# A change to a kernel

A Trainium2 kernel in Tile. Each change is traced through the code before it is run; then its result is given, and at the end why.

## The inputs

From the reference program:

~~~python
D_MODEL = 1024
BATCH = 1
SEQ = 128
DEPTH = 2
DEC_BATCH = 1
DEC_SEQ = 1024
PAST_LEN = 128
GRID_W = 64
POS_BASE = 10000.0
EPS = 1e-6
D_FF = 4 * D_MODEL
MIX_WIDTH = D_MODEL
N_MOD = 6
S5_CH = 3 * MIX_WIDTH // 4
S5_GROUP = 16
S5_GROUPS = S5_CH // S5_GROUP
S5_STATE = 64
DT_MIN = 1e-3
DT_MAX = 1e-1
FNET_CH = MIX_WIDTH - S5_CH
FNET_GROUPS = 4
FNET_GW = FNET_CH // FNET_GROUPS
POOL_WINDOWS = (2, 4, 8, 16)
POOL_GROUPS = len(POOL_WINDOWS)
POOL_CH = MIX_WIDTH // 2
POOL_GW = POOL_CH // POOL_GROUPS
GMLP_CH = MIX_WIDTH - POOL_CH
GMLP_HEADS = 4
GMLP_HD = GMLP_CH // GMLP_HEADS
GMLP_CHUNK = 128
kernel_name = "hybrid_s5_fnet_pool_gmlp_diffusion_step"
F32 = jnp.float32
~~~

The reference program's inputs, by name, type and shape:

~~~text
x_prompt: float32 [1, 128, 1024]
x_sample: float32 [1, 1024, 1024]
state_l0_s5_re: float32 [1, 2, 48, 64]
state_l0_s5_im: float32 [1, 2, 48, 64]
c: float32 [1, 1024]
c_ctx: float32 [1024]
l0_w_mod: float32 [1024, 6144]
l0_b_mod: float32 [6144]
l0_g_mix_pre: float32 [1024]
l0_g_mix_post: float32 [1024]
l0_g_ff_pre: float32 [1024]
l0_g_ff_post: float32 [1024]
l0_w_ff1: float32 [1024, 4096]
l0_w_ff2: float32 [4096, 1024]
l0_w_in: float32 [1024, 1024]
l0_w_out: float32 [1024, 1024]
l0_s5_lambda_re: float32 [2, 48, 64]
l0_s5_lambda_im: float32 [2, 48, 64]
l0_s5_log_dt: float32 [2, 48]
l0_s5_b_re: float32 [2, 48, 64, 16]
l0_s5_b_im: float32 [2, 48, 64, 16]
l0_s5_c_re: float32 [2, 48, 16, 64]
l0_s5_c_im: float32 [2, 48, 16, 64]
l0_s5_d: float32 [768]
l0_s5_w_glu: float32 [768, 768]
l0_s5_b_glu: float32 [768]
l0_fnet_w: float32 [4, 64, 64]
l0_fnet_b: float32 [4, 64]
l1_w_mod: float32 [1024, 6144]
l1_b_mod: float32 [6144]
l1_g_mix_pre: float32 [1024]
l1_g_mix_post: float32 [1024]
l1_g_ff_pre: float32 [1024]
l1_g_ff_post: float32 [1024]
l1_w_ff1: float32 [1024, 4096]
l1_w_ff2: float32 [4096, 1024]
l1_w_in: float32 [1024, 1536]
l1_w_out: float32 [1024, 1024]
l1_pool_w: float32 [4, 128, 128]
l1_pool_scale: float32 [512]
l1_gmlp_ln_g: float32 [512]
l1_gmlp_ln_b: float32 [512]
l1_gmlp_ws: float32 [4, 128, 128]
l1_gmlp_bs: float32 [4, 128]
~~~

## The kernel

This version passes the check below. Parts that the changes do not touch are left out, as marked.

~~~python
import math
from contextlib import ExitStack
import numpy as np
import concourse.bass as bass
import concourse.tile as tile
from concourse import mybir
F32 = mybir.dt.float32
FR = mybir.dt.float32r
I32 = mybir.dt.int32
BF16 = mybir.dt.bfloat16
AF = mybir.ActivationFunctionType
ALU = mybir.AluOpType
PSUM = bass.MemoryType.PSUM
D = 1024
NT = 9
EPS = 1e-6
G = 384
# ... lines 18 to 20 left out
NQ = 48
# ... lines 22 to 27 left out
TB = 3
# ... lines 29 to 33 left out
        self.K, self.names, self.n = K, names, 0
    def tile(self, shape, dtype, name=None, tag=None, bufs=None):
        self.n += 1
        return slot(self.K, self.names[(self.n - 1) % len(self.names)], shape, dtype, name)
def slot(K, n, shape, dtype=F32, name=None):
    return K.slab.tile(shape, dtype, name=name or n, tag=n)
class Acts:
    def __init__(self, K):
        self.K, self.t = K, {}
# ... lines 43 to 48 left out
def stage_tile(K, name="st"):
    return K.wst.tile([128, 8 * YC], F32, name=name, tag="st")
SLAB = [f"A{n}" for n in range(16)] + [f"W{n}" for n in range(8)] + [f"R{n}" for n in range(8)] + ["Y0", "Y1", "T"]
def ap_of(t, off, dims):
    return bass.AP(tensor=t.tensor, offset=t.offset + off, ap=[list(t.ap[0])] + [list(d) for d in dims])
def load_unit(K, src, n=1024, tags=("wh", "wl")):
    nc = K.nc
    st = stage_tile(K)
    nc.sync.dma_start(st[:, :n], src)
    wh = K.whp.tile([128, 1024], FR, name="wh", tag=tags[0])
    wl = K.wlp.tile([128, 1024], FR, name="wl", tag=tags[1])
# ... lines 60 to 62 left out
def mm3(nc, ps, sh, sl, mh, ml, start, stop, shared=False):
    nc.tensor.matmul(ps, sh, mh, start=start, stop=False, skip_group_check=shared)
    nc.tensor.matmul(ps, sh, ml, start=False, stop=False, skip_group_check=shared)
    nc.tensor.matmul(ps, sl, mh, start=False, stop=stop, skip_group_check=shared)
def bank(K, name, tags=None):
    tags = tags or K.bank_tags
    tag, bufs = tags[K.turn % len(tags)]
    K.turn += 1
    return K.psum.tile([128, 512], F32, name=name, tag=tag, bufs=bufs)
def mod_chunk(K, layer, ch):
    nc = K.nc
    ps = K.psum.tile([128, 512], F32, name="pmod", tag=K.mod_tag, bufs=2)
    sts = []
    for h in range(4):
        pool, tag = K.mod_pools[K.mod_turn % len(K.mod_pools)]
        K.mod_turn += 1
        st = stage_tile(K, "mst") if tag == "st" else pool.tile([128, 1024], F32, name="mst", tag=tag)
        nc.sync.dma_start(st[:, :1024], K.A[f"w_mod{layer}"][ch, :, h])
        sts.append((h, st))
        if len(sts) < K.mod_gather:
            continue
        for m, st in sts[::-1]:
            for k in range(2):
                kb = 2 * m + k
                j = kb % 4
                nc.tensor.matmul(ps[32 * j:32 * j + 32, :], K.csil[:, kb, :], st[:, 512 * k:512 * k + 512],
                                 start=kb < 4, stop=kb >= 4, skip_group_check=True)
# ... lines 90 to 93 left out
def mod_cols(K, layer, piece, post, plus, half, out):
    nc = K.nc
    mrow = mod_chunk(K, layer, 2 * piece + half)
# ... lines 97 to 99 left out
    bias = K.vec[layer]["b_mod"][:, 8 * piece + 4 * half:8 * piece + 4 * half + 4]
    nc.vector.tensor_reduce(out, ap_of(pc, 0, [(128, 4), (1, 2), (32, 4)]), axis=mybir.AxisListType.X, op=ALU.add)
    nc.vector.tensor_tensor(out, out, bias[:, :, None].to_broadcast([128, 4, 2]), op=ALU.add)
    if post is not None:
        nc.vector.scalar_tensor_tensor(out, out, plus, post[:, 4 * half:4 * half + 4, None].to_broadcast([128, 4, 2]),
                                       op0=ALU.add, op1=ALU.mult)
def mod_gate(K, layer, piece, post, half, dst):
# ... lines 107 to 109 left out
    mod_cols(K, layer, piece, post, 0.0, half, g)
# ... lines 111 to 113 left out
    nc.sync.dma_start(dst[:, 512 * half:512 * half + 512].rearrange("s (k n) -> k s n", n=128), row[:8, :128])
def mod_jobs(K, wanted):
    jobs = []
    for layer, name, piece, what in wanted:
        if name[0] == "g":
            out = K.tc.dram_tile([2, D], F32, name=f"gate{layer}_{piece}")
        else:
            out = K.const.tile([128, 8, 2], F32, name=f"mc{layer}_{piece}")
        K.mod[layer][name] = out
        post = K.vec[layer][what] if what else None
        for half in range(2):
            if name[0] == "g":
                jobs.append(lambda a=(K, layer, piece, post, half, out): mod_gate(*a))
            else:
                o = out[:, 4 * half:4 * half + 4]
                jobs.append(lambda a=(K, layer, piece, post, 1.0, half, o): mod_cols(*a))
    return jobs
def rms_scales(K, ys):
    nc, v = K.nc, K.nc.vector
    n = len(ys)
# ... lines 134 to 148 stand in the diff
def act_tiles(K, g):
    if K.actp is None:
        return K.made.group(g)
    ts = [K.actp.tile([128, 8, G], FR, name=n, tag=n) for n in ("ah", "al")]
    return [[t[:, kb] for kb in range(8)] for t in ts]
def transpose_group(K, g, xn, scale, shift, diag=None):
    nc = K.nc
    ah, al = act_tiles(K, g)
    for kb in range(8):
        ps = bank(K, "ptr", K.side_tags)
        for i in range(3):
            x = xn[i][:, 128 * kb:128 * kb + 128]
# ... lines 161 to 165 left out
        tmp = K.small.tile([128, G], F32, name="tmp", tag="tmp", bufs=TB)
        for lo, hi, s in group_streams(g):
            nc.scalar.activation(tmp[:, lo:hi], ps[:, lo:hi], AF.Identity, scale=scale[:, kb, s:s + 1],
                                 bias=shift[:, kb, s:s + 1])
        if kb % 8 in AHA:
            nc.scalar.activation(ah[kb], tmp, AF.Copy)
        else:
            nc.vector.tensor_copy(ah[kb], tmp)
        nc.vector.tensor_tensor(al[kb], tmp, ah[kb].bitcast(F32), op=ALU.subtract)
    return ah, al
def mm_cm(K, g, act, w, ps, kbs=range(8)):
    ah, al = act
    wh, wl = w
    for kb in kbs:
        s = slice(128 * kb, 128 * kb + 128)
        mm3(K.nc, ps[:, :G], wh[:, s], wl[:, s], ah[kb], al[kb], kb == 0, kb == 7)
def mm_tm(K, i, act, w, ps):
    ah, al = act
    c = slice(128 * i, 128 * i + 128)
    for kb in range(8):
        wh, wl = w[kb // 2]
        s = slice(512 * (kb % 2), 512 * (kb % 2) + 512)
        K.nc.tensor.matmul(ps, ah[kb][:, c], wh[:, s], start=kb == 0, stop=False)
        K.nc.tensor.matmul(ps, ah[kb][:, c], wl[:, s], start=False, stop=False)
        K.nc.tensor.matmul(ps, al[kb][:, c], wh[:, s], start=False, stop=kb == 7)
def build(tc, A):
    nc = tc.nc
    K = Ctx()
    K.tc, K.nc, K.A = tc, nc, A
    K.actp = None
    K.turn = K.mod_turn = 0
    K.mod_gather = 1
    with ExitStack() as top:
        K.const = top.enter_context(tc.tile_pool(name="const", bufs=1))
        K.small = top.enter_context(tc.tile_pool(name="small", bufs=2))
        vec = K.const.tile([128, A["vec"].shape[1]], F32, name="vec")
        nc.sync.dma_start(vec, A["vec"])
        cst = K.const.tile([128, A["cst"].shape[1]], F32, name="cst")
        nc.sync.dma_start(cst, A["cst"])
        K.ident = cst[:, 0:128]
        K.delta = cst[:, 128:144]
        K.cst = cst
        K.vec = []
        o = 16
        for layer in range(2):
            d = {}
            for name, n in VEC[layer]:
                d[name] = vec[:, o:o + n]
                o += n
            K.vec.append(d)
        csil = K.const.tile([128, 8, 32], F32, name="csil")
# ... lines 217 to 222 stand in the diff
        K.whp = top.enter_context(tc.tile_pool(name="whp", bufs=4, reuse_waits="tile"))
        K.wlp = top.enter_context(tc.tile_pool(name="wlp", bufs=4, reuse_waits="tile"))
        K.mod = [{}, {}]
        gd, yd = layer0_scan(K)
        K.psum = top.enter_context(tc.tile_pool(name="psum", bufs=1, space=PSUM, reuse_waits="tile"))
        K.bank_tags, K.side_tags = [("s0", 1), ("s1", 1), ("s2", 1)], [("t", 2)]
        K.actp = None
        K.slab = top.enter_context(tc.tile_pool(name="slab", bufs=1, reuse_waits="tile"))
        for n in SLAB:
            slot(K, n, [128, 1152], F32, "spare")
        slot(K, "E", [128, D], F32, "spare")
        mix = glu(K, gd, yd)
        for layer in range(2):
            xq = mixer_out(K, layer, mix)
            hd, hp = ff_up(K, layer, xq, K.late if layer == 0 else ())
# ... lines 238 to 240 left out
def layer0_scan(K):
    tc, nc, A = K.tc, K.nc, K.A
    v = nc.vector
    with ExitStack() as ph:
        K.bank_tags, K.side_tags = [("m", 2), ("y", 2)], [("e", 2)]
        modp = ph.enter_context(tc.tile_pool(name="modp", bufs=2))
        K.mod_row = lambda: modp.tile([128, 512], F32, name="mrow", tag="mrow")
        K.mod_tag = "m"
        K.mod_pools = [(K.whp, "wh"), (K.wlp, "wl")]
# ... lines 250 to 254 left out
        with ExitStack() as pa:
            K.psum = pa.enter_context(tc.tile_pool(name="psum_z", bufs=1, space=PSUM, reuse_waits="tile"))
# ... lines 257 to 259 left out
            with tc.tile_pool(name="io", bufs=1, reuse_waits="tile") as io:
                with tc.tile_pool(name="preptmp", bufs=1, side="right") as tmp:
                    s5_params(K, prep, tmp)
                    xsv = A["x_sample"].rearrange("(c s) d -> s c d", s=8)
                    xsd = K.xs.rearrange("(c s) d -> s c d", s=8)
                    def xtile(t):
                        return io.tile([128, D], F32, name=f"x{t}", tag=f"x{t % 6}")
                    for t in range(3, 6):
                        io.tile([128, D], F32, name="spare", tag=f"x{t}")
# ... lines 269 to 274 left out
                    def load(g):
                        for t in range(3 * g, 3 * g + 3):
                            if g:
                                xn.append(xtile(t))
# ... lines 279 to 282 left out
                    posr = tmp.tile([128, 512], F32, name="posr")
                    def normed(g):
                        if g == 0:
                            pp = bank(K, "ppos", [("p", 2)])
                            nc.tensor.matmul(pp, tab[:, 512:640], tab[:, 0:512], start=True, stop=True)
                            nc.scalar.activation(posr, pp, AF.Copy)
                        for t in range(3 * g, 3 * g + 3):
                            if t == 8:
                                continue
                            x = xn[t]
                            pp = bank(K, "ppos", [("p", 2)])
                            nc.tensor.matmul(pp, tab[:, 640 + 128 * t:768 + 128 * t], tab[:, 0:512],
                                             start=True, stop=True)
                            v.tensor_tensor(x[:, 512:], x[:, 512:], pp, op=ALU.add)
                            v.tensor_tensor(x[:, :512], x[:, :512], posr, op=ALU.add)
                        for i, r in enumerate(rms_scales(K, xn[3 * g:3 * g + 3])):
                            K.last_diag = v.tensor_scalar(diag[3 * g + i], K.ident, r, None, op0=ALU.mult)
                    order = ExitStack()
                    order.enter_context(tc.manual_schedule(engines={nc.sync.engine}))
                    load(0)
                    normed(0)
                    jobs = mod_jobs(K, ((0, "sc1", 1, "g_mix_pre"), (0, "sh1", 0, None)))
                    K.mod_pools = [(K.wst, "st")] * 3 + [(io, f"x{t}") for t in range(3, 6)]
                    for half in range(2):
                        jobs[half]()
                        jobs[2 + half]()
                    K.mod_pools = [(K.whp, "wh"), (K.wlp, "wl")]
                    first = [6, 7, 0, 1]
# ... lines 311 to 335 left out
            S = K.S5
# ... lines 337 to 347 left out
            with tc.tile_pool(name="zt", bufs=2, side="right", reuse_waits="tile") as ztp:
# ... lines 349 to 386 left out
        K.psum = ph.enter_context(tc.tile_pool(name="psum_s", bufs=1, space=PSUM, reuse_waits="tile"))
        fn_scope = ph.enter_context(ExitStack())
        fp = fn_scope.enter_context(tc.tile_pool(name="fn", bufs=1, reuse_waits="tile"))
        with tc.tile_pool(name="s5", bufs=1, side="right", reuse_waits="tile") as s5:
# ... lines 391 to 424 left out
def fnet_jobs(K, fp, zbs, yd):
    nc, A = K.nc, K.A
# ... lines 427 to 437 left out
        ps = K.psum.tile([128, 512], F32, name="pab", tag="e", bufs=2)
# ... lines 439 to 442 left out
    def step(par, n):
        i = 2 * n + 1 - par
        if n == 0:
            for b in range(2):
                acc[b] = K.psum.tile([128, 512], F32, name=f"pacc{b}", tag="m", bufs=2)
        tab = K.whp.tile([128, 1024], FR, name="wh", tag="wh")
        st = stage_tile(K)[:, :1024]
        nc.sync.dma_start(st, A["dft_s"][i])
        nc.scalar.activation(tab, st, AF.Copy)
        ps = channels(i)
        ah = fp.tile([128, 512], FR, name="fah", tag="fah", bufs=1)
        al = fp.tile([128, 512], FR, name="fal", tag="fal", bufs=1)
        nc.scalar.activation(ah, ps, AF.Copy)
        v.tensor_tensor(al, ps, ah.bitcast(F32), op=ALU.subtract)
        for cs in range(2):
            cols = slice(256 * cs, 256 * cs + 256)
            th, tl = tab[:, 0:512][:, cols], tab[:, 512:1024][:, cols]
            for b in range(2):
                o = slice(256 * b + 128 * cs, 256 * b + 128 * cs + 128)
                mm3(nc, acc[b][:, cols], ah[:, o], al[:, o], th, tl, n == 0 and cs == 0, n == 3, True)
                if par == 0 and cs == 0:
                    for x in (ah, al):
                        nc.tensor.matmul(acc[b][:, 511:512], x[:, o].bitcast(F32), sign[:, (7 - i) // 2 % 2:(7 - i) // 2 % 2 + 1],
                                         start=False, stop=False, skip_group_check=True)
        if n < 3:
            return
        for b in range(2):
            raw = fp.tile([128, 512], F32, name="fraw", tag="fal", bufs=1)
            nc.scalar.activation(raw, acc[b], AF.Copy)
            if par == 0:
                even[b] = pm = fp.tile([128, 512], F32, name=f"fe{b}")
            else:
                pm = fp.tile([128, 512], F32, name="fo", tag="fah", bufs=1)
            sine = raw[:, 256:511]
            v.tensor_tensor(pm[:, 1:256], raw[:, 1:256], sine, op=ALU.add)
            v.tensor_tensor(pm[:, 257:512], raw[:, 1:256], sine, op=ALU.subtract)
            nc.scalar.activation(ap_of(pm, 0, [(256, 2)]), ap_of(raw, 0, [(511, 2)]), AF.Copy)
            if par == 0:
                continue
            ev = even[b]
            for h, (op, rop) in enumerate(((ALU.add, ALU.subtract), (ALU.subtract, ALU.add))):
                y = fp.tile([128, 512], F32, name="fy", tag="fy", bufs=1)
                v.tensor_tensor(y[:, 0:257], ev[:, 0:257], pm[:, 0:257], op=op)
                v.tensor_tensor(y[:, 511:256:-1], ev[:, 257:512], pm[:, 257:512], op=rop)
                nc.sync.dma_start(yd[b, :, 512 * h:512 * h + 512], y)
    def prompt():
        ps = channels(8)
# ... lines 490 to 507 left out
def glu(K, gd, yd):
    tc, nc, A = K.tc, K.nc, K.A
    v = nc.vector
    made = Acts(K)
    acts = [made.group(g) for g in range(3)]
    if True:
        where = Slots(K, *(f"R{n}" for n in range(8)), "Y0", "Y1", "T", "W7")
        gh, gl = [], []
        for g in range(3):
            for out, name in ((gh, "gh"), (gl, "gl")):
                parts = [where.tile([128, 3, G], FR, name) for _ in range(2)]
                out.append([parts[b // 3][:, b % 3] for b in range(6)])
        misc = slot(K, "E", [128, D], F32, "misc")
        ggs = slot(K, "W6", [128, 2, G], F32, "gg")
        for b in range(6):
            gt = stage_tile(K, "gt")
            nc.sync.dma_start(gt, gd[b])
            for g in range(3):
                for c0, view in nat(gt, g):
                    n = 8 * view.shape[1]
# ... lines 528 to 533 left out
        for b in range(2):
            yb = stage_tile(K, "gt")
            nc.sync.dma_start(yb[:, :1152], yd[b])
            for g in range(3):
                ps = bank(K, "pf", K.side_tags)
                nc.tensor.matmul(ps[:, :G], fw[:, b], yb[:, G * g:G * g + G], start=True, stop=True)
                bias = K.vec[0]["fnet_b"][:, b:b + 1]
                tmp = K.small.tile([128, G], F32, name="tmp", tag="tmp", bufs=TB)
                ah, al = acts[g]
                nc.scalar.activation(ah[6 + b], ps[:, :G], AF.Identity, bias=bias)
                v.tensor_scalar(tmp, ps[:, :G], bias, None, op0=ALU.add)
                v.tensor_tensor(al[6 + b], tmp, ah[6 + b].bitcast(F32), op=ALU.subtract)
        for o in range(6):
            wh, wl = load_unit(K, A["w_glu"][o], 768)
            for g in range(3):
                ps = bank(K, "pg")
                for kb in range(6):
                    s = slice(128 * kb, 128 * kb + 128)
                    mm3(nc, ps[:, :G], wh[:, s], wl[:, s], gh[g][kb], gl[g][kb], kb == 0, kb == 5)
                k = (3 * o + g) % 2
                sig = misc[:, G * k:G * k + G]
                nc.scalar.activation(sig, ps[:, :G], AF.Sigmoid, bias=K.vec[0]["b_glu"][:, o:o + 1])
# ... lines 556 to 558 left out
                ah, al = acts[g]
                nc.scalar.activation(ah[o], gg, AF.Copy)
                v.tensor_tensor(al[o], gg, ah[o].bitcast(F32), op=ALU.subtract)
    return acts
def norm_load(K, layer, which, s, t):
    gate = K.mod[layer]["gt1" if which == 0 else "gt2"]
    K.nc.sync.dma_start(t, gate[s:s + 1, :].to_broadcast([128, D]))
    return t
def add_normed(K, layer, which, gt, tiles, ys):
    nc, A = K.nc, K.A
    v = nc.vector
    last = layer == 1 and which == 1
    rs = [r for y in ys for r in rms_scales(K, [y])] if last else rms_scales(K, ys)
    xts = []
    for t, y in zip(tiles, ys):
        xt = stage_tile(K, "xr")[:, :D]
        xts.append(xt)
        if t == 8:
            nc.sync.dma_start(xt, A["x_prompt"] if layer == 0 and which == 0 else K.xpd)
        else:
            nc.sync.dma_start(xt, K.xs[128 * t:128 * t + 128, :])
        v.tensor_tensor(y, y, gt[int(t == 8)], op=ALU.mult)
    for t, y, xt, r in zip(tiles, ys, xts, rs):
        if last:
            out = A["out_p"] if t == 8 else A["out_s"][128 * t:128 * t + 128, :]
        else:
            out = K.xpd if t == 8 else K.xs[128 * t:128 * t + 128, :]
        v.scalar_tensor_tensor(y, y, r, xt, op0=ALU.mult, op1=ALU.add)
        nc.sync.dma_start(out, y)
    if last:
# ... lines 589 to 650 stand in the diff
    w = [[load_unit(K, A[f"w_out{layer}"][0, n]) for n in range(4)], []]
    whp, wlp = K.whp, K.wlp
    K.whp = K.wlp = Slots(K, *(f"W{n}" for n in range(8)))
    for n in range(4):
# ... lines 655 to 674 stand in the diff
    v = nc.vector
    hd = [tc.dram_tile([4, 128, 7, 512], F32, name=f"hd{layer}_{c}") for c in range(4)]
    hp = [tc.dram_tile([128, 8, 2, 2, 32], F32, name=f"hp{layer}_{c}") for c in range(4)]
    hp2, hs = Slots(K, "W3", "W4", "W5"), Slots(K, "R4", "R6")
    K.mod_row = lambda: hs.tile([128, 512], F32, "mrow")
    K.mod_tag = "t"
    K.mod_pools = [(Slots(K, "E"), "mst"), (K.wst, "st")]
    K.mod_gather = 2
    def pair(p):
        raw = []
        for n in range(2):
            st = stage_tile(K)
            nc.sync.dma_start(st[:, :1024], A[f"w_ff1_{layer}"][2 * p + n])
            raw += [st[:, 0:512], st[:, 512:1024]]
        a11, a12, a21, a22 = raw
        ps = {x: K.psum.tile([128, 2, 512], F32, name=f"pu{x}", tag=f"s{(k + p) % 3}", bufs=1)
              for k, x in enumerate("ABC")}
        ca, cb = slot(K, "W6", [128, 2, 2, 288], F32, "c"), slot(K, "W7", [128, 1152], F32, "c")
        u, u7 = cb[:, 576:1088], stage_tile(K, "u")[:, :512]
        w, half = {}, [None]
        def split(i, x):
            if half[0] is None:
                half[0] = [pl.tile([128, 1024], FR, name=n, tag=n) for pl, n in ((K.whp, "wh"), (K.wlp, "wl"))]
                w[i] = [t[:, :512] for t in half[0]]
            else:
                w[i] = [t[:, 512:] for t in half[0]]
                half[0] = None
            wh, wl = w[i]
            nc.scalar.activation(wh, x, AF.Copy)
            v.tensor_tensor(wl, x, wh.bitcast(F32), op=ALU.subtract)
        def weights(i):
            if i == 1:
                split(1, a11)
            elif i == 2:
                split(2, a12)
            elif i == 6:
                v.tensor_tensor(u, a21, a22, op=ALU.add)
                split(5, u)
                v.tensor_tensor(u, u, a11, op=ALU.add)
                split(6, u)
            elif i == 7:
                v.tensor_tensor(u7, a11, a21, op=ALU.add)
                split(7, u7)
            elif i == 3:
                v.tensor_tensor(u, u, a12, op=ALU.add)
                split(3, u)
            elif i == 4:
                split(4, a22)
        def product(x, i, start, js):
            if i not in w:
                weights(i)
            wh, wl = w[i]
            for j in js:
                h, l = xq[j][i]
                for kb in range(4):
                    s = slice(128 * kb, 128 * kb + 128)
                    mm3(nc, ps[x][:, j, :288], wh[:, s], wl[:, s], h[:, kb], l[:, kb], start and kb == 0, kb == 3, True)
# ... lines 732 to 734 left out
        def store_prompt(n, half, h):
            nc.sync.dma_start(hp[c][:, 2 * q + n, :, half], h[:, :, 256:288])
# ... lines 737 to 739 left out
        for ks in ((11, 22), (12, 21)):
            x = hp2.tile([128, 2, 2, 288], F32, "h")
            hh.update({k: x[:, n] for n, k in enumerate(ks)})
        def run(js):
            g = slice(js[0], js[-1] + 1)
            part = lambda x: ps[x][:, g, :288]
            def copied(x, k):
                nc.scalar.activation(cs[k][:, g], part(x), AF.Copy)
            def hidden(k, x, c):
                h = hh[k][:, g]
                v.tensor_tensor(h, part(x), cs[c][:, g], op=ALU.subtract)
                v.scalar_tensor_tensor(h, h, 0.0, h, op0=ALU.max, op1=ALU.mult)
            product("A", 1, True, js)
# ... lines 753 to 762 stand in the diff
            hidden(12, "C", 2)
            product("A", 4, False, js)
            h = hh[21][:, g]
            nc.scalar.activation(h, part("A"), AF.Relu)
            nc.scalar.activation(h, h, AF.Square)
        for js in ((0,), (1,)) if p == 0 else ((0, 1),):
            run(js)
        h11, h22, h12, h21 = (hh[k] for k in (11, 22, 12, 21))
# ... lines 771 to 781 left out
        rt = [hs.tile([128, 2, 512], F32, "hsum") for _ in range(2)]
# ... lines 783 to 795 left out
    K.mod_gather = 1
# ... lines 797 to 800 left out
def ff_down(K, layer, hd, hp):
    tc, nc, A = K.tc, K.nc, K.A
    v = nc.vector
    zq = {(a, b, n): slot(K, f"W{4 * a + 2 * b + n}", [128, 2, 512], F32, "z") for a in range(2) for b in range(2)
          for n in range(2)}
    zr = [slot(K, f"R{n}", [128, 2, 512], F32, "zr") for n in range(6)]
    zpr = slot(K, "R6", [128, 2, 512], F32, "zpr")
# ... lines 808 to 813 left out
    hraw = Slots(K, "A6", "A7", "A8")
    pp = Slots(K, "A9", "A10")
    up, up7 = Slots(K, "Y0", "Y1"), Slots(K, "T")
    w2p = Slots(K, *(f"A{n}" for n in range(11, 16)))
    loads = [0]
    def weight_tile():
        loads[0] += 1
        if loads[0] % 8 < 3:
            return stage_tile(K, "raw")[:, :1024].rearrange("p (q n) -> p q n", q=2)
        return w2p.tile([128, 2, 512], F32, "raw")
    turn = 0
    for c in range(4):
        nq = (2, 2 if c < 3 else 1)
        nb = 2 * sum(nq)
        hpt = stage_tile(K, "hpt")[:, :1024].rearrange("p (b n) -> p b n", b=8)
        nc.sync.dma_start(hpt[:, :nb], hp[c][:, :nb].rearrange("p b j h n -> p b (j h n)"))
        hph = pp.tile([128, 8, 128], FR, name="hph", tag="hph")
        hpl = pp.tile([128, 8, 128], FR, name="hpl", tag="hpl")
        nc.scalar.activation(hph[:, :nb], hpt[:, :nb], AF.Copy)
        v.tensor_tensor(hpl[:, :nb], hpt[:, :nb], hph[:, :nb].bitcast(F32), op=ALU.subtract)
        ppr = [K.psum.tile([128, 512], F32, name="ppr", tag="t", bufs=2) for _ in range(2)]
        us = [up.tile([128, 2, 512], F32, "u") for _ in range(2)]
# ... lines 836 to 843 left out
        for i in (5, 0, 6, 1, 7, 4, 3, 2):
            ps = []
            if i:
                for a in range(2):
                    ps.append(K.psum.tile([128, 2, 512], F32, name="pz", tag=f"s{turn % 3}", bufs=1))
                    turn += 1
            for s in range(2):
# ... lines 851 to 859 left out
                plain = {1: (0, 0), 2: (0, 1), 0: (1, 0), 4: (1, 1)}.get(i)
                w = quad(s, *plain) if plain else u
                wh = K.whp.tile([128, 1024], FR, name="wh", tag="wh").rearrange("p (q n) -> p q n", q=2)[:, :n]
                wl = K.wlp.tile([128, 1024], FR, name="wl", tag="wl").rearrange("p (q n) -> p q n", q=2)[:, :n]
                nc.scalar.activation(wh, w, AF.Copy)
                v.tensor_tensor(wl, w, wh.bitcast(F32), op=ALU.subtract)
                if plain:
                    o, k = plain
                    for q in range(n):
                        b = 4 * s + 2 * q + k
                        first = i in (1, 0) and s == 0 and q == 0
                        end = i in (2, 4) and s == 1 and q == n - 1
                        nc.tensor.matmul(ppr[o], hph[:, b], wh[:, q], start=first, stop=False, skip_group_check=True)
# ... lines 873 to 878 left out
                hh = hq.tile([128, 2, 512], FR, name="hh", tag="hh", bufs=3)[:, :n]
                hl = hq.tile([128, 2, 512], FR, name="hl", tag="hl", bufs=3)[:, :n]
                if i == 1:
                    nc.scalar.activation(hh, x, AF.Copy, scale=-1.0)
                    v.scalar_tensor_tensor(hl, x, -1.0, hh.bitcast(F32), op0=ALU.mult, op1=ALU.subtract)
                else:
                    nc.scalar.activation(hh, x, AF.Copy)
                    v.tensor_tensor(hl, x, hh.bitcast(F32), op=ALU.subtract)
                for tp in range(4):
                    t = slice(128 * tp, 128 * tp + 128)
                    o = ps[tp // 2][:, tp % 2]
                    for q in range(n):
                        nc.tensor.matmul(o, hh[:, q, t], wh[:, q], start=s == 0 and q == 0, stop=False)
                        nc.tensor.matmul(o, hh[:, q, t], wl[:, q], start=False, stop=False)
                        nc.tensor.matmul(o, hl[:, q, t], wh[:, q], start=False, stop=s == 1 and q == n - 1)
            for a in range(2 if i else 0):
                for b in range(2):
# ... lines 896 to 900 left out
                    if c == 3:
                        for to, x, y, op in ZC.get(i, ()):
# ... lines 903 to 910 left out
    fh = [slot(K, n, [128, 2, 512], FR, "fh") for n in ("R7", "Y0")]
    fl = [slot(K, n, [128, 2, 512], FR, "fl") for n in ("E", "Y1")]
    g2 = slot(K, "T", [128, 2, 2, 128], FR, "g2")
    gh, gl = g2[:, 0], g2[:, 1]
    for a, src in ((0, hd[3][3, :, 0:2, :]), (1, hd[3][3, :, 2:5:2, :])):
        x = stage_tile(K, "hr")[:, :1024].rearrange("p (q n) -> p q n", q=2)
        nc.sync.dma_start(x, src)
        nc.scalar.activation(fh[a], x, AF.Copy)
        v.tensor_tensor(fl[a], x, fh[a].bitcast(F32), op=ALU.subtract)
    x = stage_tile(K, "hr")[:, :256].rearrange("p (q n) -> p q n", q=2)
    nc.sync.dma_start(x, hp[3][:, 6:8].rearrange("p b j h n -> p b (j h n)"))
    nc.scalar.activation(gh, x, AF.Copy)
    v.tensor_tensor(gl, x, gh.bitcast(F32), op=ALU.subtract)
    gt = [norm_load(K, layer, 1, s, slot(K, f"R{s}", [128, D], F32, "gt")) for s in range(2)]
    y = {8: zpr}
    acts = []
# ... lines 927 to 933 stand in the diff
                wh, wl = w2[n]
                if t == 8:
                    h, l = gh[:, n], gl[:, n]
                else:
                    k = (0, 3)[half] if n == 0 else (1, 2)[half]
                    s = slice(256 * a + 128 * b, 256 * a + 128 * b + 128)
                    h, l = fh[k // 2][:, k % 2, s], fl[k // 2][:, k % 2, s]
                    y[t] = zq[a, b, half]
                for o in range(2):
                    m = slice(512 * o, 512 * o + 512)
# ... lines 944 to 947 left out
        ts = sorted(tiles)
        ys = [y[t].rearrange("p o n -> p (o n)") for t in ts]
        add_normed(K, layer, 1, gt, ts, ys)
        if layer == 0:
            acts.append(transpose_group(K, ts[0] // 3, ys, K.mod[1]["sc1"], K.mod[1]["sh1"]))
    return acts
def layer1_mixer(K, acts):
    tc, nc, A = K.tc, K.nc, K.A
# ... lines 956 to 962 stand in the diff
    if True:
        misc = slot(K, "E", [128, D], F32, "misc")
        misc2 = slot(K, "T", [128, 2, 144], F32, "misc2")
        pw = misc[:, 0:512].rearrange("p (b n) -> p b n", b=4)
        nc.sync.dma_start(pw, A["pool_w"])
        inv = misc[:, 512:576].rearrange("p (b n) -> p b n", b=4)
        nc.sync.dma_start(inv, A["pool_inv"])
        w = [load_unit(K, A["w_in1"][4 + b]) for b in range(4)]
# ... lines 971 to 975 left out
        for b in range(4):
            w = load_unit(K, A["w_in1"][b])
            zt = [zs.tile([128, 1040], F32, "zp"), misc[:, 608 + 144 * (b % 2):752 + 144 * (b % 2)]]
            for x, n in zip(zt, (1024, 128)):
# ... lines 980 to 989 left out
            for s, n in enumerate((1024, 128)):
# ... lines 991 to 1002 left out
                for k, x in enumerate((0, n - h)):
                    v.tensor_tensor(ends[:, k, :h], s0[:, x:x + h], inv[:, b, 8 * k:8 * k + h], op=ALU.mult)
                    v.tensor_tensor(u0[:, x:x + h], ends[:, k, :h], u0[:, x:x + h], op=ALU.subtract)
            for g in range(3):
# ... lines 1007 to 1009 left out
                    nc.tensor.matmul(ps[:, lo:hi], pw[:, b], zt[s][:, o:o + hi - lo], start=lo == 0, stop=True,
                                     skip_group_check=True)
                nc.scalar.activation(mx[g][b], ps[:, :G], AF.Copy, scale=V["pool_scale"][:, b:b + 1])
    if True:
        m0, m1 = (slot(K, n, [128, 1152], F32, "misc") for n in ("R7", "R6"))
        bc = [m0[:, 0:512], m0[:, 512:1024], m1[:, 0:512]]
        for k in range(3):
            nc.sync.dma_start(bc[k], A["gm_rows"][:, k].to_broadcast([128, 512]))
# ... lines 1018 to 1029 stand in the diff
                vt = vt2[i // 2][:, i % 2]
                nc.scalar.activation(vt.rearrange("p h d -> p (h d)"), ps, AF.Gelu_apprx_tanh)
                st = mm[:, 1096:1120].rearrange("p (h x) -> p h x", x=6)
                for h in range(4):
                    v.bn_stats(st[:, h], vt[:, h])
                    v.bn_aggr(mv[:, 4 * i + h], st[:, h])
                vts.append(vt)
            rs = mm[:, 1048:1096].rearrange("p (k x) -> p k x", x=12)
            v.tensor_scalar(rs[:, 0], mv[:, :, 1], EPS, None, op0=ALU.add)
            nc.scalar.activation(rs[:, 1], rs[:, 0], AF.Sqrt)
            v.reciprocal(rs[:, 1], rs[:, 1])
            v.tensor_tensor(rs[:, 2], rs[:, 1], rs[:, 1], op=ALU.mult)
            v.tensor_tensor(rs[:, 2], rs[:, 2], rs[:, 0], op=ALU.mult)
            v.tensor_scalar(rs[:, 2], rs[:, 2], -0.5, 1.5, op0=ALU.mult, op1=ALU.add)
            v.tensor_tensor(rs[:, 3], rs[:, 1], rs[:, 2], op=ALU.mult)
            return vts, mv, rs
        svt = Slots(K, "T")
        def gated(g, vts, mv, rs):
            tmps = svt.tile([128, 2, 4, 128], F32, "svt")
            for i in range(3):
                vt = vts[i]
                c = slice(128 * i, 128 * i + 128)
                for h in range(4):
                    k = 4 * i + h
                    v.tensor_scalar(vt[:, h], vt[:, h], mv[:, k, 0:1], rs[:, 3, k:k + 1], op0=ALU.subtract, op1=ALU.mult)
                v2 = vt.rearrange("p h d -> p (h d)")
# ... lines 1056 to 1058 left out
                for h in range(4):
                    nc.tensor.matmul(sv[:, 128 * h:128 * h + 128], vt[:, h], ws[:, h], start=h == 0, stop=True,
                                     skip_group_check=True)
                tmp = tmps[:, i % 2]
                v.tensor_tensor(tmp.rearrange("p h q -> p (h q)"), sv, bc[2], op=ALU.add)
                for k in range(2):
                    o = mp[g][2 + k][:, :, c]
                    v.tensor_tensor(o, o, tmp[:, 2 * k:2 * k + 2], op=ALU.mult)
            ah, al = made.group(g)
# ... lines 1068 to 1077 stand in the diff
def exp_parts(K, pool, x, n):
    nc = K.nc
    T = lambda name, dt=F32: pool.tile([128, n], dt, name=name, tag=name)
    v = nc.vector
    xc, k, r, q, p, e = T("ex_xc"), T("ex_k"), T("ex_r"), T("ex_q"), T("ex_p"), T("ex_e", I32)
    v.tensor_scalar(xc, x, -87.0, 88.0, op0=ALU.max, op1=ALU.min)
    v.tensor_scalar(k, xc, 1.4426950408889634, MAGIC, op0=ALU.mult, op1=ALU.add)
    v.tensor_scalar(k, k, MAGIC, None, op0=ALU.subtract)
# ... lines 1086 to 1096 left out
def s5_params(K, prep, tmp):
    nc, A = K.nc, K.A
    S = K.S5 = Ctx()
    S.col = prep.tile([128, 5, NQ], F32, name="s5col")
    nc.sync.dma_start(S.col, A["s5_col"])
    S.ntab = tmp.tile([128, 2, 34], F32, name="ntab")
    nc.sync.dma_start(S.ntab, A["s5_n"])
def s5_inputs(K, prep, tmp):
    nc, A, S = K.nc, K.A, K.S5
    S.b_in = tmp.tile([128, 2, NQ, 16], F32, name="s5b")
# ... lines 1107 to 1110 left out
    K.last_load = nc.sync.dma_start(S.d, A["s5_d"])
def s5_prep(K, prep, tmp):
# ... lines 1113 to 1121 left out
    T = lambda name, n=NQ: tmp.tile([128, n], F32, name=name, tag=name)
    lr, li, ldt = col[:, 0], col[:, 1], col[:, 2]
    dt, x, th, em, mag = T("dt"), T("x"), T("th"), T("em"), T("mag")
    pw, p = exp_parts(K, tmp, ldt, NQ)
# ... lines 1126 to 1128 left out
    pw, p = exp_parts(K, tmp, x, NQ)
# ... lines 1130 to 1132 left out
    inv = 1.0 / (2.0 * math.pi)
    ch = float(np.float32(round(inv * 2 ** 14) / 2 ** 14))
    cm = float(np.float32(inv - ch))
    t1, hi, lo, f, ff, g = T("t1"), T("hi"), T("lo"), T("f"), T("ff"), T("g")
# ... lines 1137 to 1149 left out
    for dst, n0, n, q in ((fe, 0, 10, 0), (fe, 0, 10, 24), (rr, 10, 24, 0), (rr, 10, 24, 24)):
        ta = tmp.tile([128, 24, n], F32, name="ta", tag="ta")
        tb = tmp.tile([128, 24, n], F32, name="tb", tag="tb")
# ... lines 1153 to 1158 left out
        tr = tmp.tile([128, 24, n], F32, name="tr", tag="tr")
# ... lines 1160 to 1211 left out
def s5_tables(K, pool, hb, ef):
# ... lines 1213 to 1216 left out
    def T(shape, name, bufs=1):
        return pool.tile(shape, F32, name=name, tag=name, bufs=bufs)
# ... lines 1219 to 1234 left out
        ps = K.psum.tile([128, 512], F32, name="pet", tag="e", bufs=2)
# ... lines 1236 to 1271 left out
def s5_inputs_of(K, pool, hb, zd):
# ... lines 1273 to 1277 left out
    def T(shape, name, bufs):
        return pool.tile(shape, F32, name=name, tag=name, bufs=bufs)
# ... lines 1280 to 1300 left out
    for q in range(4):
        nc.scalar.activation(rho[:, q], K.cst[:, 144 + SC * (q // 2):144 + SC * (q // 2 + 1)], AF.Copy,
                             scale=S.rho[:, q0 + q:q0 + q + 1])
# ... lines 1304 to 1312 left out
def s5_scan(K, pool, hb, W, fin):
# ... lines 1314 to 1317 left out
    def T(shape, name, bufs=1):
        return pool.tile(shape, F32, name=name, tag=name, bufs=bufs)
# ... lines 1320 to 1358 left out
    py = [K.psum.tile([128, 512], F32, name=f"py{par}", tag="y", bufs=2) for par in range(2)]
# ... lines 1360 to 1382 left out
def cols(a):
# ... lines 1384 to 1502 left out
    for name, shape in _OUTS.items():
# ... lines 1504 to 1508 left out
    st = got["out_state"].reshape(2, 64, 2, HB, 2, 2).transpose(2, 4, 3, 5, 0, 1).reshape(2, 1, 2, 48, 64)
    return (got["out_p"].reshape(1, 128, 1024), got["out_s"].reshape(1, 1024, 1024),
            np.ascontiguousarray(st[0]), np.ascontiguousarray(st[1]))
~~~

## The check

Each version is built for the chip and then run in the instruction-level simulator with its race detector on. The run must end, and the outputs must be finite and agree with the reference within bounds. A version can fail by a data race, a semaphore race, a deadlock, NaN or inf, wrong values, a read of memory that it has not written, or a refusal by the build. The simulator fills memory that was never written with NaN and refuses most reads of bytes that still belong to an earlier tile. Tile gives a tile its slot at its first write; tiles of one tag take their slots in the order in which the code first writes them, while other ready work may be reordered; a deadlock over slots is found when the kernel is built.

## Change 1, to the kernel above

~~~diff
--- before.py
+++ after.py
@@ -134,15 +134,17 @@
     t = K.small.tile([128, 6, 3], F32, name="rms", tag="rms", bufs=4)
     for i, y in enumerate(ys):
         junk = K.small.tile([128, D], BF16, name="junk", tag="junk", bufs=1)
-        nc.scalar.activation(junk, y, AF.Square, accum_out=t[:, 0, i:i + 1])
+        nc.scalar.activation(junk, y, AF.Square, scale=0.5 / math.sqrt(D), accum_out=t[:, 0, i:i + 1])
     t = t[:, :, :n]
-    v.tensor_scalar(t[:, 1], t[:, 0], 1.0 / D, EPS, op0=ALU.mult, op1=ALU.add)
-    nc.scalar.activation(t[:, 2], t[:, 1], AF.Sqrt)
+    nc.scalar.activation(t[:, 2], t[:, 0], AF.Sqrt, bias=K.eps)
+    v.tensor_scalar(t[:, 1], t[:, 0], EPS / 4, None, op0=ALU.add)
     v.reciprocal(t[:, 3], t[:, 2])
-    v.tensor_tensor(t[:, 4], t[:, 3], t[:, 3], op=ALU.mult)
-    v.tensor_tensor(t[:, 4], t[:, 4], t[:, 1], op=ALU.mult)
-    v.tensor_scalar(t[:, 4], t[:, 4], -0.5, 1.5, op0=ALU.mult, op1=ALU.add)
-    v.tensor_tensor(t[:, 5], t[:, 3], t[:, 4], op=ALU.mult)
+    if n == 1:
+        v.scalar_tensor_tensor(t[:, 4], t[:, 1], t[:, 3], t[:, 2], op0=ALU.mult, op1=ALU.add)
+    else:
+        v.tensor_tensor(t[:, 4], t[:, 1], t[:, 3], op=ALU.mult)
+        v.tensor_tensor(t[:, 4], t[:, 4], t[:, 2], op=ALU.add)
+    v.reciprocal(t[:, 5], t[:, 4])
     return [t[:, 5, i:i + 1] for i in range(n)]
 def group_streams(g):
     return [(0, 384, 0)] if g < 2 else [(0, 256, 0), (256, 384, 1)]
@@ -217,6 +219,8 @@
         nc.gpsimd.memset(csil, 0.0)
         nc.scalar.activation(csil[:, :, 0:2], vec[:, 0:16].rearrange("p (k s) -> p k s", s=2), AF.Silu)
         K.csil = csil
+        K.eps = K.const.tile([128, 1], F32, name="eps")
+        nc.gpsimd.memset(K.eps, EPS / 4)
         K.xs = tc.dram_tile([D, D], F32, name="xs")
         K.xpd = tc.dram_tile([128, D], F32, name="xpd")
         K.wst = top.enter_context(tc.tile_pool(name="wst", bufs=4, reuse_waits="tile"))
@@ -589,62 +593,88 @@
         return
     for y, r in zip(ys, rms_scales(K, ys)):
         v.tensor_scalar(y, y, r, None, op0=ALU.mult)
+PLACE = {t: (n // 4, n % 4 // 2, n % 2) for n, t in enumerate((0, 1, 2, 6, 7, 3, 4, 5))}
 XQ = {}
-for _ks, _ns in (([(j, i, p) for i in (1, 2) for j in (0, 1) for p in "hl"], [f"A{n}" for n in range(8)]),
-                 ([(0, 6, "h"), (0, 6, "l"), (1, 6, "h"), (0, 5, "h"), (0, 5, "l"), (0, 7, "h"), (0, 7, "l"), (0, 3, "h")],
-                  [f"A{n}" for n in range(8, 16)]),
-                 ([(0, 3, "l"), (0, 4, "h"), (0, 4, "l")], ["W0", "W1", "W2"]),
-                 ([(1, 6, "l"), (1, 5, "h"), (1, 5, "l")], ["Y0", "Y1", "T"]),
-                 ([(1, 7, "h"), (1, 7, "l"), (1, 3, "h"), (1, 3, "l")], ["R0", "R1", "R2", "R3"]),
-                 ([(1, 4, "h"), (1, 4, "l")], ["R5", "R7"])):
-    XQ.update(zip(_ks, _ns))
-def raw_tile(K, t, y, raw, scale, shift):
+for _j, _ns in ((0, "A0 A1 A2 A3 A4 A11 A12 A13 A14 A15 R0 R1 R3 W0"),
+                (1, "A5 A6 A7 A8 A9 A10 W1 W2 Y0 Y1 T R2 R5 R7")):
+    XQ.update(zip([(_j, i, p) for i in (1, 2, 5, 6, 7, 3, 4) for p in "hl"], _ns.split()))
+def raw_tile(K, t, y, raw, scale, shift, both=False):
     nc = K.nc
     v = nc.vector
+    tmp = stage_tile(K, "praw")[:, :1024].rearrange("p (k n) -> p k n", k=8) if t == 8 else None
     for kh in range(2):
         ps = bank(K, "ptr", K.side_tags)
         for k in range(4):
             nc.tensor.transpose(ps[:, 128 * k:128 * k + 128], y[:, 512 * kh + 128 * k:512 * kh + 128 * k + 128], K.ident)
         for k in range(4):
             kb = 4 * kh + k
+            x = ps[:, 128 * k:128 * k + 128]
             if t == 8:
-                for j in range(2):
-                    for b in range(2):
-                        nc.scalar.activation(raw[j][2 * kh + b][:, k, 256:288],
-                                             ps[:, 128 * k + 64 * j + 32 * b:128 * k + 64 * j + 32 * b + 32],
-                                             AF.Identity, scale=scale[:, kb, 1:2], bias=shift[:, kb, 1:2])
+                nc.scalar.activation(tmp[:, kb], x, AF.Identity, scale=scale[:, kb, 1:2], bias=shift[:, kb, 1:2])
                 continue
-            o = raw[t // 4][2 * kh + t % 4 // 2][:, k, 128 * (t % 2):128 * (t % 2) + 128]
-            x = ps[:, 128 * k:128 * k + 128]
-            if k % 2:
+            j, half, b = PLACE[t]
+            o = raw[j][2 * kh + half][:, k, 128 * b:128 * b + 128]
+            if both and k % 2:
                 v.tensor_scalar(o, x, scale[:, kb, 0:1], shift[:, kb, 0:1], op0=ALU.mult, op1=ALU.add)
             else:
                 nc.scalar.activation(o, x, AF.Identity, scale=scale[:, kb, 0:1], bias=shift[:, kb, 0:1])
-def factors(K, j, raw, xq):
+        if t == 8:
+            for j in range(2):
+                for half in range(2):
+                    o = 64 * j + 32 * half
+                    nc.gpsimd.tensor_copy(raw[j][2 * kh + half][:, :, 256:288], tmp[:, 4 * kh:4 * kh + 4, o:o + 32])
+def factor_steps(K, j, raw, xq, parts):
     nc = K.nc
     v = nc.vector
     b11, b12, b21, b22 = raw
-    def split(i, x):
-        h, l = xq[j][i] = [slot(K, XQ[j, i, p], [128, 4, 288], FR, f"x{j}{i}{p}") for p in "hl"]
+    def tiles(i):
+        if i not in xq[j]:
+            xq[j][i] = [slot(K, XQ[j, i, p], [128, 4, 288], FR, f"x{j}{i}{p}") for p in "hl"]
+        return xq[j][i]
+    def first(i, x, cols):
+        h, _ = tiles(i)
+        nc.scalar.activation(h[:, :, cols], x[:, :, cols], AF.Copy, scale=-1.0 if i == 1 else 1.0)
+    def rest(i, x, cols):
+        h, l = (y[:, :, cols] for y in tiles(i))
         if i == 1:
-            nc.scalar.activation(h, x, AF.Copy, scale=-1.0)
-            v.scalar_tensor_tensor(l, x, -1.0, h.bitcast(F32), op0=ALU.mult, op1=ALU.subtract)
+            v.scalar_tensor_tensor(l, x[:, :, cols], -1.0, h.bitcast(F32), op0=ALU.mult, op1=ALU.subtract)
         else:
-            nc.scalar.activation(h, x, AF.Copy)
-            v.tensor_tensor(l, x, h.bitcast(F32), op=ALU.subtract)
-    split(1, b11)
-    split(2, b21)
-    v.tensor_tensor(b11, b11, b12, op=ALU.subtract)
-    split(5, b11)
-    v.tensor_tensor(b11, b11, b22, op=ALU.add)
-    split(6, b11)
-    v.tensor_tensor(b12, b12, b22, op=ALU.subtract)
-    split(7, b12)
-    split(3, b22)
-    v.tensor_tensor(b21, b21, b11, op=ALU.subtract)
-    split(4, b21)
+            v.tensor_tensor(l, x[:, :, cols], h.bitcast(F32), op=ALU.subtract)
+    def summed(x, y, op, cols):
+        v.tensor_tensor(x[:, :, cols], x[:, :, cols], y[:, :, cols], op=op)
+    whole = slice(0, 288)
+    steps = []
+    def step(*fs):
+        steps.append(lambda: [f[0](*f[1:]) for f in fs])
+    def plain(cols):
+        return (first, 1, b11, cols), (rest, 1, b11, cols), (first, 2, b21, cols)
+    if len(parts) == 1:
+        step((first, 1, b11, whole), (first, 2, b21, whole), (rest, 1, b11, whole))
+        step((summed, b11, b12, ALU.subtract, whole), (first, 5, b11, whole))
+        step((rest, 2, b21, whole))
+    else:
+        step((first, 1, b11, whole), (first, 2, b21, whole), (rest, 1, b11, whole))
+        step((rest, 2, b21, whole))
+    for cols in parts:
+        if len(parts) > 1:
+            step((summed, b11, b12, ALU.subtract, cols), (first, 5, b11, cols))
+            step((summed, b12, b22, ALU.subtract, cols), (first, 7, b12, cols))
+        step((rest, 5, b11, cols))
+        step((summed, b11, b22, ALU.add, cols), (first, 6, b11, cols))
+        if len(parts) == 1:
+            step((summed, b12, b22, ALU.subtract, cols), (first, 7, b12, cols))
+        else:
+            step((rest, 7, b12, cols))
+        step((rest, 6, b11, cols), (first, 3, b22, cols))
+        step((summed, b21, b11, ALU.subtract, cols))
+        if len(parts) == 1:
+            step((rest, 7, b12, cols))
+        step((rest, 3, b22, cols), (first, 4, b21, cols))
+        step((rest, 4, b21, cols))
+    return steps
 def mixer_out(K, layer, acts):
-    nc, A = K.nc, K.A
+    tc, nc, A = K.tc, K.nc, K.A
+    v = nc.vector
     raw = [[slot(K, f"R{4 * j + n}", [128, 4, 288], F32, "raw") for n in range(4)] for j in range(2)]
     yp = Slots(K, "Y0", "Y1", "E")
     m = K.mod[layer]
@@ -655,20 +685,86 @@
         w[1].append(load_unit(K, A[f"w_out{layer}"][1, n]))
     K.whp, K.wlp = whp, wlp
     gt = norm_load(K, layer, 0, 0, slot(K, "T", [128, D], F32, "gt"))
-    y = {}
-    for t, h in [(t, h) for h in range(2) for t in range(3)] + [(t, h) for t in (3, 8, 4, 5, 6, 7) for h in range(2)]:
+    y, sums = {}, {}
+    todo = []
+    def fill(n):
+        for _ in range(min(n, len(todo))):
+            todo.pop(0)()
+    def inverse(x, t, k):
+        v.reciprocal(t[:, k + 1], t[:, k])
+        v.scalar_tensor_tensor(t[:, k + 2], x, t[:, k + 1], t[:, k], op0=ALU.mult, op1=ALU.add)
+        v.reciprocal(t[:, k + 2], t[:, k + 2])
+        return t[:, k + 2]
+    def squares(x, out):
+        n = x.shape[1]
+        junk = K.small.tile([128, D], BF16, name="junk", tag="junk", bufs=1)
+        nc.scalar.activation(junk[:, :n], x, AF.Square, scale=0.5 / math.sqrt(D), accum_out=out)
+    def half_out(t, h):
         if h == 0:
             y[t] = yp.tile([128, D], F32, "y")
+            sums[t] = K.small.tile([128, 12, 1], F32, name="rms", tag="rms2", bufs=4)
+        g = gt
+        if t == 8:
+            if h == 0:
+                sums["g"] = norm_load(K, layer, 0, 1, stage_tile(K, "gt")[:, :D])
+            g = sums["g"]
+        s = sums[t]
+        c = slice(512 * h, 512 * h + 512)
         ps = bank(K, "po")
         mm_tm(K, t % 3, acts[t // 3], w[h], ps)
-        nc.scalar.activation(y[t][:, 512 * h:512 * h + 512], ps, AF.Copy)
-        if h == 1:
-            g = norm_load(K, layer, 0, 1, stage_tile(K, "gt")[:, :D]) if t == 8 else gt
-            add_normed(K, layer, 0, {int(t == 8): g}, [t], [y[t]])
-            raw_tile(K, t, y[t], raw, m["sc2"], m["sh2"])
+        squares(ps, s[:, h])
+        if h == 0:
+            nc.scalar.activation(s[:, 2], s[:, 0], AF.Identity, bias=K.eps)
+        v.tensor_tensor(y[t][:, c], ps, g[:, c], op=ALU.mult)
+    def normed(t, between=(1, 1, 0)):
+        s = sums[t]
+        xt = stage_tile(K, "xr")[:, :D]
+        if t == 8:
+            nc.sync.dma_start(xt, A["x_prompt"] if layer == 0 else K.xpd)
+        else:
+            nc.sync.dma_start(xt, K.xs[128 * t:128 * t + 128, :])
+        nc.scalar.activation(s[:, 4], s[:, 1], AF.Sqrt, bias=s[:, 2])
+        fill(between[0])
+        v.tensor_tensor(s[:, 3], s[:, 1], s[:, 2], op=ALU.add)
+        r = inverse(s[:, 3], s, 4)
+        v.scalar_tensor_tensor(y[t], y[t], r, xt, op0=ALU.mult, op1=ALU.add)
+        nc.sync.dma_start(K.xpd if t == 8 else K.xs[128 * t:128 * t + 128, :], y[t])
+        squares(y[t], s[:, 7])
+        nc.scalar.activation(s[:, 9], s[:, 7], AF.Sqrt, bias=K.eps)
+        fill(between[1])
+        v.tensor_scalar(s[:, 8], s[:, 7], EPS / 4, None, op0=ALU.add)
+        r = inverse(s[:, 8], s, 9)
+        v.tensor_scalar(y[t], y[t], r, None, op0=ALU.mult)
+        raw_tile(K, t, y[t], raw, m["sc2"], m["sh2"], t == 5)
+        fill(between[2])
     xq = [{}, {}]
-    for j in range(2):
-        factors(K, j, raw[j], xq)
+    with tc.manual_schedule(engines={v.engine}):
+        for h in range(2):
+            for t in range(3):
+                half_out(t, h)
+                if h:
+                    normed(t)
+        for t in (8, 6):
+            for h in range(2):
+                half_out(t, h)
+            normed(t)
+        todo += factor_steps(K, 0, raw[0], xq, [slice(0, 288)])
+        for h in range(2):
+            half_out(7, h)
+        normed(7, (1, 1, 1))
+        for t in (3, 4, 5):
+            half_out(t, 0)
+            fill(2 if t < 5 else 3)
+        last = todo.pop()
+        fill(99)
+        for t in (3, 4):
+            half_out(t, 1)
+            normed(t)
+        todo += factor_steps(K, 1, raw[1], xq, [slice(0, 128), slice(128, 288)])
+        half_out(5, 1)
+        todo.insert(2, last)
+        normed(5, (1, 2, 9))
+        fill(99)
     return xq
 def ff_up(K, layer, xq, jobs):
     tc, nc, A = K.tc, K.nc, K.A
@@ -753,10 +849,13 @@
             copied("A", 1)
             product("B", 2, True, js)
             hidden(11, "B", 1)
-            product("A", 6, False, js)
-            copied("A", 2)
-            product("C", 5, True, js)
-            copied("C", 5)
+            for i in (5, 6) if js == (1,) else (6, 5):
+                if i == 6:
+                    product("A", 6, False, js)
+                    copied("A", 2)
+                else:
+                    product("C", 5, True, js)
+                    copied("C", 5)
             product("A", 7, False, js)
             hidden(22, "A", 5)
             product("C", 3, False, js)
@@ -927,7 +1026,7 @@
     K.made = Acts(K)
     for tiles in ((2, 0, 1), (3, 4, 5), (8, 6, 7)) if layer == 0 else ((2,), (3,), (6,), (7,), (8,), (0,), (1,), (4,), (5,)):
         for t in tiles:
-            a, half, b = t // 4, t % 4 // 2, t % 2
+            a, half, b = PLACE.get(t, (0, 0, 0))
             po = K.psum.tile([128, 2, 512], F32, name="pz", tag=f"s{turn % 3}", bufs=1)
             turn += 1
             for n in range(2):
@@ -956,7 +1055,7 @@
     v = nc.vector
     V = K.vec[1]
     mp = [[slot(K, n, [128, 2, G], F32, "mx") for n in ns] for ns in
-          (("W0", "W1", "Y0", "Y1"), ("W2", "W3", "R2", "R3"), ("W4", "W5", "R4", "R5"))]
+          (("W0", "W1", "Y0", "Y1"), ("W4", "W5", "R4", "R5"), ("W2", "W3", "R2", "R3"))]
     mx = [[ts[kb // 2][:, kb % 2] for kb in range(8)] for ts in mp]
     made = Acts(K)
     zs, ws2 = Slots(K, "W6", "W7"), Slots(K, "R0", "R1")
@@ -1018,12 +1117,12 @@
         ws = m1[:, 512:1024].rearrange("p (h q) -> p h q", h=4)
         nc.sync.dma_start(ws, A["gm_ws"])
         w = [load_unit(K, A["w_in1v"][n]) for n in range(4)]
-        out = []
+        out = [None] * 3
         def values(g):
             vts = []
-            mm = (m0, m1)[g % 2]
+            mm = (m0, m1)[g // 2]
             mv = mm[:, 1024:1048].rearrange("p (k x) -> p k x", x=2)
-            vt2 = [slot(K, n, [128, 2, 4, 128], F32, "vt") for n in (("W6", "R0"), ("W7", "R1"))[g % 2]]
+            vt2 = [slot(K, n, [128, 2, 4, 128], F32, "vt") for n in (("W6", "R0"), ("W7", "R1"))[g // 2]]
             for i in range(3):
                 ps = bank(K, "pvv")
                 mm_tm(K, i, acts[g], w, ps)
@@ -1068,10 +1167,10 @@
             for kb in range(8):
                 nc.scalar.activation(ah[kb], mx[g][kb], AF.Copy)
                 v.tensor_tensor(al[kb], mx[g][kb], ah[kb].bitcast(F32), op=ALU.subtract)
-            out.append((ah, al))
+            out[g] = ah, al
         held = values(0)
-        for g in range(3):
-            nxt = values(g + 1) if g < 2 else None
+        for g in (0, 2, 1):
+            nxt = values({0: 2, 2: 1}[g]) if g != 1 else None
             gated(g, *held)
             held = nxt
     return out
~~~

### Trace

1. The diff, hunk by hunk.
 - `rms_scales`: the square is scaled by `0.5 / math.sqrt(D)`, Sqrt takes `bias=K.eps`, and the refinement is rewritten on the `rms` tile [128, 6, 3].
 - `build`: a const tile `eps` [128, 1], set by GpSimd.
 - Before `mixer_out`: `PLACE`; a new `XQ` slot map; `raw_tile` goes through a stage tile for t == 8; `factors` becomes `factor_steps` with column parts.
 - `mixer_out`: `half_out` and `normed`, tag `rms2` (4 bufs), new tile order 0, 1, 2, 8, 6, 7, 3, 4, 5, and `tc.manual_schedule(engines={v.engine})`.
 - `ff_up`: order of products 5 and 6 when `js == (1,)`.
 - `ff_down`: placement by `PLACE`.
 - `layer1_mixer`: `mp` slots of groups 1 and 2 swapped; group order 0, 2, 1; the parity index becomes `g // 2`.

2. `rms_scales`. With scale 0.5/sqrt(D), `t[:, 0]` is mean/4. `t[:, 2]` = sqrt(mean/4 + EPS/4) = s/2, where s is the wanted root. `t[:, 4]` = a/t2 + t2 with a = s²/4, which is s. `t[:, 5]` = 1/s. The algebra is a Newton step, and an error in Sqrt enters only squared. For n == 1 the scalar `t[:, 3]` is [128, 1], as a per-partition scalar needs. `K.eps` is written in `build` before `layer0_scan` runs. The function holds.

3. `PLACE`. Enumeration gives 0:(0,0,0), 1:(0,0,1), 2:(0,1,0), 6:(0,1,1), 7:(1,0,0), 3:(1,0,1), 4:(1,1,0), 5:(1,1,1). `raw_tile` writes `raw[j][2 * kh + half]` at column 128·b. `ff_down` reads column `256 * a + 128 * b` and `zq[a, b, half]` from the same triple, so writer and reader agree. Prompt columns 256:288 are written by `nc.gpsimd.tensor_copy` from an SBUF stage tile, so no PSUM operand reaches GpSimd.

4. Slots of y and sums in `mixer_out`. y cycles Y0, Y1, E over 0,1,2 / 8,6,7 / 3,4,5. y[8] needs y[0] finished, and `normed(0)` stands before `half_out(8, 0)`. y[3], y[4], y[5] need 8, 6, 7 finished, and all three `normed` calls precede. `rms2` with 4 slots: tile 5 is the ninth and takes tile 6's slot (fifth), already done. These close. `half_out` writes `s[:, 0]`, `s[:, 1]`, `s[:, 2]` before `normed` reads `s[:, 1]` and `s[:, 2]`.

5. Factor slots for j = 0. `XQ` gives 1: A0/A1, 2: A2/A3, 5: A4/A11, 6: A12/A13, 7: A14/A15, 3: R0/R1, 4: R3/W0. Raw of j = 0 is b11 R0, b12 R1, b21 R2, b22 R3, in one part.
 - 3h in R0 needs b11 released. Its last reader is `summed, b21, b11`, one step after `first, 3`. `first` runs on ScalarE, which is not in the manual schedule, and `rest, 3` on VectorE comes after that sum. No cycle.
 - 3l in R1 needs `rest, 7` done, which precedes `rest, 3`.
 - 4h in R3 needs `rest, 3`, which precedes.
 - 4l in W0 needs the second-half weights released, whose last use is `half_out(5, 1)`. That step is held back by `last = todo.pop()` and put back by `todo.insert(2, last)` after `half_out(5, 1)`. Closed.
 Which acts tiles the A slots hold for each group is left out.

6. Factor slots for j = 1. `XQ` zips i = 1, 2, 5, 6, 7, 3, 4 with A5 A6, A7 A8, A9 A10, W1 W2, Y0 Y1, T R2, R5 R7. Raw of j = 1 is b11 R4, b12 R5, b21 R6, b22 R7. The call is `factor_steps(K, 1, raw[1], xq, [slice(0, 128), slice(128, 288)])`.
 - The early whole steps (1 and 2) read b11 and b21, which hold tiles 7 and 3 and the prompt. Tile 5 goes only to half 1, that is b12 and b22. Reading them before `raw_tile(5)` is sound.
 - `normed(5, (1, 2, 9))` takes step 0, then step 1 and `last`, then the nine steps of columns 0:128. The closing `fill(99)` takes the nine of 128:288.
 - 3l in R2 needs b21 of j = 0, last read by `last`, already issued. T, Y0, Y1, W1 and W2 have their last readers in earlier code.

7. Can 4h and 4l of j = 1 get their slots? Each new tile is [128, 4, 288] = 1152 words, the whole slot, in a pool with `bufs=1`. So 4l, first written by `rest, 4` on columns 0:128, needs b22 in R7 released by all its accessors.
 - Accessors of b22 still to come in code: for columns 128:288, `(summed, b12, b22, ALU.subtract, cols)`, `(summed, b11, b22, ALU.add, cols)`, `(first, 3, b22, cols)` and `(rest, 3, b22, cols)`.
 - The three of these on VectorE stand after `step((rest, 4, b21, cols))` of the first part, because the loop `for cols in parts:` runs all nine steps before the second part begins.
 Likewise 4h in R5 needs b12 released, yet `(summed, b12, b22, ...)` and `(rest, 7, b12, cols)` of the second part still lie ahead, and first-part `rest, 4` reads 4h.

8. Could VectorE run the second part first? Without a fixed order it could: the second-part sums need nothing from first-part `rest, 4`. But the block is under `with tc.manual_schedule(engines={v.engine}):`, whose evident purpose is to hold VectorE to code order; the care with `last` in step 5 fits that. Under that order, first-part `rest, 4` waits for R7, and R7 waits for VectorE instructions queued behind it. This is a cycle.

9. Could matching byte positions save it? `rest, 4` would overwrite R7 columns 0:128, which the first part has finished with, so by bytes alone it would be harmless. But a slot passes on only when the earlier tile is released, and b22 is still live as a tile. The slices do not split the tile into separate slots. The suspicion stands.

10. Remaining places.
 - `ff_up`: when `js == (1,)`, C's first product (5, start True) still precedes its product 3, and A's order 6, 7 is kept. Fine.
 - `layer1_mixer`: the order 0, 2, 1 with `g // 2` gives vt slots (W6, R0), (W7, R1), (W6, R0), and `values(1)` stands after `gated(0)`. `out[g]` keeps group positions.
 - Whether `made.group(0)` shares an A slot with old group 1 rests on lines left out. In the printed lines, `values(1)` does not read the new act tiles, so unordered engines could run it first.

11. Weighing. Arithmetic, placement and the j = 0 slots close. The j = 1 split meets a cycle that needs no particular timing: first-part `rest, 4` against the second-part readers of b22 (R7) and b12 (R5), with VectorE in code order. A slot cycle is found at build, before any value is computed. The remaining doubt is how strictly `manual_schedule` binds. The forecast is a deadlock.

Verdict before the run: it deadlocks (chance of passing: 10 in 100).

### Result

The version deadlocked.

~~~text
DeadlockException: Deadlock detected!
Tile raw_9721 (needed by I-9722, InstDMACopy from kernel.py::940) is waiting for a slot of tag 'A11' of pool 'slab' (bufs=1); all of that tag's slots are held by x05l_5228.
Tile raw_9723 (needed by I-9724, InstDMACopy from kernel.py::940) is waiting for a slot of tag 'A12' of pool 'slab' (bufs=1); all of that tag's slots are held by x06h_5287.
Tile raw_9786 (needed by I-9787, InstDMACopy from kernel.py::940) is waiting for a slot of tag 'A13' of pool 'slab' (bufs=1); all of that tag's slots are held by x06l_5288.
Tile raw_9823 (needed by I-9824, InstDMACopy from kernel.py::940) is waiting for a slot of tag 'A14' of pool 'slab' (bufs=1); all of that tag's slots are held by x07h_5322.
Tile raw_10117 (needed by I-10118, InstDMACopy from kernel.py::940) is waiting for a slot of tag 'A15' of pool 'slab' (bufs=1); all of that tag's slots are held by x07l_5323.
Tile c_5896 (needed by I-5957, InstTensorTensor from kernel.py::807) is waiting for a slot of tag 'W7' of pool 'slab' (bufs=1); all of that tag's slots are held by c_5619.
Tile x14h_5584 (needed by I-5586, InstActivation from kernel.py::636) is waiting for a slot of tag 'R5' of pool 'slab' (bufs=1); all of that tag's slots are held by raw_4612.
Tile mst_6134 (needed by I-6135, InstDMACopy from kernel.py::80) is waiting for a slot of tag 'st' of pool 'wst' (bufs=4); all of that tag's slots are held by mst_6126, st_5888, st_5890, u_5897.
Tile puB_5893 (needed by I-5931, InstMatmult from kernel.py::64) is waiting for a slot of tag 's2' of pool 'psum' (bufs=1); all of that tag's slots are held by puC_5617.
Tile mst_6132 (needed by I-6133, InstDMACopy from kernel.py::80) is waiting for a slot of tag 'E' of pool 'slab' (bufs=1); all of that tag's slots are held by mst_6124.
Tile c_5895 (needed by I-5928, InstActivation from kernel.py::843) is waiting for a slot of tag 'W6' of pool 'slab' (bufs=1); all of that tag's slots are held by c_5618.
[cut]
~~~

## Trying a fix

Step 7 found it: `x14h_5584` waits for R5, held by `raw_4612`, the b12 of j = 1, whose second-part readers are queued behind first-part `rest, 4`. The same order would stop 4l at R7. Both parts must finish with b12 and b22 before their factor-4 writes.

~~~diff
--- before.py
+++ after.py
@@ -670,6 +670,6 @@
         if len(parts) == 1:
             step((rest, 7, b12, cols))
-        step((rest, 3, b22, cols), (first, 4, b21, cols))
-        step((rest, 4, b21, cols))
+    step(*((rest, 3, b22, cols) for cols in parts), *((first, 4, b21, cols) for cols in parts))
+    step(*((rest, 4, b21, cols) for cols in parts))
     return steps
 def mixer_out(K, layer, acts):
~~~

All reads of b12 precede the first write of 4h, and all reads of b22 precede that of 4l, so R5 and R7 can pass on. For j = 0 the eleven steps and `last` are unchanged. For j = 1 the loop yields fourteen steps plus two; fill 9 and the closing fill both follow `raw_tile`. The cut message may hide a later slot cycle, with `layer1_mixer` and its new group order the main doubt. Chance of passing: 79 in 100.

The patched version passed the check.

The run confirms that `x14h` and its pair can take R5 and R7 once both column parts have read b12 and b22, and that no later slot cycle remains; the patched version was not run on a chip. The patch cures the fault. It gives up the part-by-part finish of factor 4, and adds slightly more order than needed: first-part `rest, 3` could have stayed in the loop.

## Why change 1 failed

The rule comes from the code (`bufs=1`, the manual schedule) and the message: a slot passes on as a whole, so disjoint columns do not release it. Before the change `factors` ran once for each j over whole tiles, and `split(4, b21)` came last, behind `split(7, b12)` and `split(3, b22)`. Every reader of the two source tiles was therefore ahead of the first write of factor 4.

On a chip. The build stops while the instructions are being ordered, so no program exists and nothing reaches a chip.

The trace in hindsight. The forecast of a deadlock was right. Steps 7 and 8 decided it, and both hold. The message prints the R5 edge, at the ScalarE write of `first, 4`; step 8 led with the R7 edge, which holds in the code but is not printed. Step 8 rested on a guess about `manual_schedule` ("evident purpose"), which the failure and the pass of the patched version, a change of step order alone, both support. Step 9's doubt over byte positions is settled: disjoint columns did not release the slot. Steps 5 and 10 left questions to left-out lines, about the acts tiles in the A slots and `made.group(0)`. The patched version leaves those places as they were and passes, so they hold no fault that the check finds.

To carry over. When a loop is split into column parts and a result tile takes over a one-buffer slot from a source tile, check that no later part still uses the source after the result's first write, above all on an engine held to code order.
